# Two-layer transformer with stick-breaking, differential, sliding-window and memory attention

A Trainium2 kernel in Tile, and a series of changes to it. Each change is traced through the code, then its result is given.

The first layer splits activations and weights into high and low F32R parts, projects them with three products per term, and runs stick-breaking, differential and memory attention before an output projection. The second layer builds sliding-window keys and values, then loops over 128 query blocks that score, transpose and multiply with values at fixed step lags, while projections are issued from a `fill` list. TensorE forms the products and transposes in PSUM banks, VectorE and ScalarE handle splitting, softmax and evacuation, GpSimd takes a share of the splitting, and DMAs move tiles between DRAM and tagged SBUF pools. Tile dependencies and slot releases order the engines, and `PinnedCore` additionally keeps chosen engines, mostly TensorE, in program order.

## The inputs

The reference program's inputs, by name, type and shape:

~~~text
x: float32 [1, 2048, 1024]
mem: float32 [1, 256, 1024]
positions: int32 [1, 2048]
w_in_even: float32 [1, 1024, 3584]
w_memkv_even: float32 [1, 1024, 512]
diff_lambda_even: float32 [1, 4, 32]
diff_subln_even: float32 [1, 64]
w_out_even: float32 [1, 1024, 1024]
ln_g_even: float32 [1, 1024]
ln_b_even: float32 [1, 1024]
w_in_odd: float32 [1, 1024, 2432]
w_memkv_odd: float32 [1, 1024, 512]
sinks_odd: float32 [1, 12]
w_out_odd: float32 [1, 1024, 1024]
ln_g_odd: float32 [1, 1024]
ln_b_odd: float32 [1, 1024]
~~~

## The kernel

This version passes the check below. Parts that the changes do not touch are left out, as marked.

~~~python
import math
from contextlib import ExitStack, contextmanager
import concourse.bass as bass
import concourse.tile as tile
from concourse import mybir
F32 = mybir.dt.float32
F32R = mybir.dt.float32r
BF16 = mybir.dt.bfloat16
I32 = mybir.dt.int32
AF = mybir.ActivationFunctionType
ALU = mybir.AluOpType
AX = mybir.AxisListType
S = 2048
D = 1024
P = 128
NB = S // P
TC = 512
NT = S // TC
NEG = -1e30
ALPHA = 4.0 ** 0.25
EPS = 1e-5
LAMBDA_INIT = 0.8 - 0.6 * math.exp(-0.3 * 0)
TWO_PI = 2.0 * math.pi
# ... lines 24 to 26 left out
MAGIC = 12582912.0
GK = (7, 9, 11)
WK = (3, 6)
FT = 1
GATES_A = 3
VBLOCKS = 5
MIX = 1024
HEAD = 2
AHEAD = 2
GROUPS = ((), (), (0, 1), (2, 3), (4,), (), (), (5, 6))
EVAC_C = "A"
FILL = 0.95
SHUF_D = [4, 5, 6, 7, 0, 1, 2, 3] + list(range(8, 32))
SHUF_S = [8, 9, 10, 11, 12, 13, 14, 15, 0, 1, 2, 3, 4, 5, 6, 7] + list(range(16, 32))
class Pinned:
    def __init__(self, eng, tc):
        self.eng, self.tc = eng, tc
    def __getattr__(self, name):
        f = getattr(self.eng, name)
        def call(*a, **k):
            return self.tc.keep_in_program_order(f(*a, **k))
        return call
class PinnedCore:
    def __init__(self, nc, tc, engines=("tensor", "vector", "scalar", "gpsimd")):
        for e in ("sync", "tensor", "vector", "scalar", "gpsimd"):
            setattr(self, e, Pinned(getattr(nc, e), tc) if e in engines else getattr(nc, e))
class Net:
    def __init__(self, ctx, tc, ins, out):
# ... lines 55 to 58 left out
        self.sb = ctx.enter_context(tc.tile_pool(name="sb", bufs=1))
        self.dr = ctx.enter_context(tc.tile_pool(name="dr", bufs=1, space=bass.MemoryType.DRAM))
# ... lines 61 to 67 left out
    def phase(self, bufs, banks, side="left"):
        with ExitStack() as ctx:
            layer = {k: (n, ctx.enter_context(self.tc.tile_pool(name=self.nm("p" + k), bufs=1, side=side, reuse_waits="tile")))
                     for k, n in bufs.items()}
            if banks:
                ps = ctx.enter_context(self.tc.tile_pool(name=self.nm("pp"), bufs=1, space=bass.MemoryType.PSUM, reuse_waits="tile"))
                layer.update({"ps" + k: (n, ps) for k, n in banks.items()})
            self.layers.append(layer)
            yield
            self.layers.remove(layer)
    def pool(self, tag):
        return next((layer[tag] for layer in reversed(self.layers) if tag in layer), None)
    def t(self, tag, dt=F32, shape=None):
        width = {"big": 2048, "wo": 1024, "row": 2176, "ex": 2048, "w": 1024, "rx": 1024, "gb": 1024, "kv": 2048}.get(tag, 512)
        n, pool = self.pool(tag)
        return pool.tile([P, width] if shape is None else shape, dt, tag=tag, bufs=n, name=self.nm(tag))
    def psum(self, tag, shape=None):
        n, pool = self.pool("ps" + tag)
        return pool.tile([P, 512] if shape is None else shape, F32, tag=tag, bufs=n, name=self.nm("ps" + tag))
    def tiny(self, w=8, dt=F32, tag="tiny", bufs=12):
        return self.sb.tile([P, w], dt, tag=tag, bufs=bufs, name=self.nm(tag))
    def dma(self, out, in_, eng=None):
        out, in_ = (x.bitcast(F32) if x.dtype == F32R else x for x in (out, in_))
        (eng or self.nc.sync).dma_start(out, in_)
# ... lines 92 to 100 left out
    def consts(self):
        nc, sb = self.nc, self.sb
        self.ident = sb.tile([P, P], F32, name="ident")
        self.dma(self.ident, self.i["consts"][0])
        self.identb = sb.tile([P, P], BF16, name="identb")
        nc.vector.tensor_copy(self.identb, self.ident)
        self.mask = sb.tile([P, 3 * P + 2], BF16, name="mask")
        nc.vector.memset(self.mask[:, :2 * P], 0.0)
        nc.vector.memset(self.mask[:, 3 * P:], NEG)
        self.load_mask(3, 2)
        self.freq = sb.tile([P, 2], F32, name="freq")
        self.dma(self.freq, self.i["freq"])
        self.halfpi = sb.tile([P, 1], F32, name="halfpi")
        nc.vector.memset(self.halfpi, math.pi / 2)
        self.zero = sb.tile([P, 1], F32, name="zero")
        nc.vector.memset(self.zero, 0.0)
        self.mhalf = sb.tile([P, 8], F32, name="mhalf")
        nc.vector.memset(self.mhalf, -0.5)
        dl = self.t("c2")
        self.dma(dl[:, :128], self.i["dl"].partition_broadcast(P))
        pr = self.t("c2")[:, :64]
        dlv = dl[:, :128].rearrange("p (a b c) -> p a b c", a=2, b=2)
        nc.vector.tensor_mul(pr.rearrange("p (a c) -> p a c", a=2), dlv[:, :, 0, :], dlv[:, :, 1, :])
        sm = self.tiny(2)
        nc.vector.reduce_sum(sm, pr.rearrange("p (a c) -> p a c", a=2), axis=AX.X)
        ex = self.tiny(2)
        nc.scalar.activation(ex, sm, AF.Exp)
        self.nlam = sb.tile([P, 1], F32, name="nlam")
        nc.vector.tensor_sub(self.nlam, ex[:, 1:2], ex[:, 0:1])
        nc.vector.tensor_scalar_add(self.nlam, self.nlam, -LAMBDA_INIT)
        self.subg = sb.tile([P, 1], F32, name="subg")
        sg = self.tiny(1)
        for k in range(2):
            self.dma(sg[64 * k:64 * k + 64], self.i["subln"])
        nc.vector.tensor_scalar_mul(self.subg, sg, 1.0 - LAMBDA_INIT)
        self.nsink = sb.tile([P, 12], F32, name="nsink")
        self.dma(self.nsink, self.i["sinks"].partition_broadcast(P))
        nc.vector.tensor_scalar_mul(self.nsink, self.nsink, -1.0)
    def load_mask(self, k, place):
        t = self.t("c2")
        self.dma(t[:, :P], self.i["consts"][k])
        self.nc.vector.tensor_copy(self.mask[:, place * P:place * P + P], t[:, :P])
# ... lines 143 to 154 left out
                nc.vector.scalar_tensor_tensor(ang, n, -c, ang, ALU.mult, ALU.add)
            nc.vector.tensor_scalar(ang, ang, math.pi, -math.pi, ALU.min, ALU.max)
            nc.scalar.activation(n, ang, AF.Abs)
            sink(t, n, ang)
            yield
    def wtile(self, src):
        w, (fill,) = self.wtile_steps(src, 1, self.nc.gpsimd)
        fill()
        return w
    def wtile_steps(self, src, n, eng):
        nc = self.nc
        raw = self.t("raw" if self.pool("raw") else "w", F32, [P, 1024])
        hi, lo = self.t("w", F32R), self.t("w", F32R)
        def fill(k):
            sl = slice(k * 1024 // n, (k + 1) * 1024 // n)
            self.dma(raw[:, sl], src[:, sl])
            nc.scalar.copy(hi[:, sl], raw[:, sl])
            eng.tensor_sub(lo[:, sl], raw[:, sl], hi[:, sl].bitcast(F32))
        return (tuple(x.rearrange("p (c f) -> p c f", c=8) for x in (hi, lo)), [lambda k=k: fill(k) for k in range(n)])
    def split(self, raw, tag):
        nc = self.nc
        hi, lo = self.t(tag, F32R), self.t(tag, F32R)
        nc.scalar.copy(hi, raw)
        nc.vector.tensor_sub(lo, raw, hi.bitcast(F32))
        return hi, lo
    def load_x(self, between):
        nc = self.nc
        self.xs = []
        for t in range(NT):
            row = []
            for h in range(2):
                tag = "kv" if 2 * t + h < 3 else "qs" if t < 2 else "big"
                hi, lo = (self.t(tag, F32R, [P, 2048]) for _ in range(2))
                n = 1024 if t or h else 512
                for c in range(0, 2048, n):
                    raw = self.t("w")[:, :n]
                    self.dma(raw, self.i["xT"][t, h, :, c:c + n])
                    nc.scalar.copy(hi[:, c:c + n], raw)
                    nc.vector.tensor_sub(lo[:, c:c + n], raw, hi[:, c:c + n].bitcast(F32))
                    for f in between.get((t, h, c), ()):
                        f()
                row.append((hi, lo))
            self.xs.append(row)
    def xpart(self, t, c, k, sl=slice(0, 512)):
        v = self.xs[t][c // 4][k].rearrange("p (c t) -> p c t", c=4)
        return v[:, c % 4, sl]
    def proj_t(self, w, t):
        return self.proj_side([w], t)[0]
    def proj_side(self, ws, t):
        out = [self.psum("mm") for _ in ws]
        for c in range(8):
            for ps, w in zip(out, ws):
                for k, (a, b) in enumerate(((0, 0), (0, 1), (1, 0))):
                    self.nc.tensor.matmul(ps, w[a][:, c, :], self.xpart(t, c, b), start=(c == k == 0), stop=(c == 7 and k == 2))
        return out
    def spill_parts(self, ps, dst, t, scale=None):
        nc = self.nc
        hi = self.t("c2", F32R)
        lo = self.t("c2", F32R)
        if scale is None:
            nc.scalar.copy(hi, ps)
            nc.vector.tensor_sub(lo, ps, hi.bitcast(F32))
        else:
            nc.scalar.mul(hi, ps, scale)
            nc.vector.scalar_tensor_tensor(lo, ps, scale, hi.bitcast(F32), ALU.mult, ALU.subtract)
        self.dma(dst[0, :, t * TC:(t + 1) * TC], hi)
        self.dma(dst[1, :, t * TC:(t + 1) * TC], lo)
    def rope(self, ps, cs, sn, shuf, t):
        nc = self.nc
        sl = slice(t * TC, (t + 1) * TC)
# ... lines 225 to 227 left out
        nc.vector.stream_shuffle(sw, q, shuf)
        nc.gpsimd.tensor_mul(q, q, cs[:, sl])
        nc.vector.tensor_mul(sw, sw, sn[:, sl])
        nc.vector.tensor_add(q, q, sw)
        return q
    def layer1_proj(self):
        nc, dr = self.nc, self.dr
        W = self.i["we"]
        plain, self.nc = nc, PinnedCore(nc, self.tc, ("sync",))
        (w0, fill0), (w1, fill1) = (self.wtile_steps(W[f], 2, nc.vector) for f in (0, 3))
        ws = [w0, w1]
        fill0[0]()
        self.load_x({(0, 0, 0): fill1[:1], (0, 0, 1536): [fill0[1], fill1[1]], (1, 1, 1024): [self.consts]})
        self.nc = PinnedCore(plain, self.tc, ("tensor",))
        self.rope1 = dr.tile([2, P, S], F32, name="rope1")
        self.rope2 = dr.tile([2, P, S], F32, name="rope2")
        self.sbq = [dr.tile([2, P, S], F32R, name=f"sbq{p}") for p in range(3)]
        self.sbk = [dr.tile([2, P, S], F32R, name=f"sbk{p}") for p in range(3)]
        self.dfq = [dr.tile([2, P, S], F32R, name=f"dfq{p}") for p in range(3)]
        self.dfk = [dr.tile([2, P, S], F32R, name=f"dfk{p}") for p in range(3)]
        self.om = dr.tile([2, P, S], F32, name="om")
        self.v1 = dr.tile([NB, P, 768], F32, name="v1")
        self.silu = [dr.tile([P, S], F32, name=f"silu{f}") for f in range(6)]
        self.m1 = dr.tile([8, P, S], F32, name="m1")
        self.mq = dr.tile([2, NT, P, 2, TC], F32R, name="mq")
        mem = self.load_mem()
        kvs = self.memkv(self.i["wme"], mem, True)
        self.mk2 = dr.tile([2, P, 2, 2, 256], F32R, name="mk2")
        self.mv2 = dr.tile([P, 2, 256], F32, name="mv2")
        tables = self.rope_all()
        next(kvs)
        rows = [18, 19, 1, 4, 2, 5]
        for t in range(NT):
            pair = self.proj_side(ws, 0) if t == 0 else (self.proj_t(w, t) for w in ws)
            for ps, dst in zip(pair, (self.sbq[0], self.sbk[0])):
                self.spill_parts(ps, dst, t)
            if t == 2:
                nxt = self.wtile(W[rows[0]])
            if t == 3:
                next(kvs)
        for k, dst in enumerate((0, 1, self.sbq[1], self.sbk[1], self.sbq[2], self.sbk[2])):
            w = nxt
            for t in range(NT):
                ps = self.proj_t(w, t)
                if k < 2:
                    q = self.t("c2")
# ... lines 274 to 319 left out
    def rope_all(self):
        nc = self.nc
        def sink(dst):
            def store(t, ab, ang):
                nc.scalar.activation(ang, ang, AF.Sin)
                nc.scalar.activation(ab, ab, AF.Sin, bias=self.halfpi, scale=-1.0)
                self.dma(dst[0, :, t * TC:(t + 1) * TC], ab)
                self.dma(dst[1, :, t * TC:(t + 1) * TC], ang)
            return store
        yield from self.rope_tables(0, sink(self.rope1))
        yield from self.rope_tables(1, sink(self.rope2))
    def vtile(self, g):
# ... lines 332 to 338 left out
        return wv
    def values(self, g, ws, side):
        nc = self.nc
        wv = ws[0]
        for b in range(NB):
# ... lines 344 to 355 left out
            if b == 8:
                ws[0] = self.vtile(g + 1) if g < 2 else self.wtile(self.i["we"][9])
    def dup_parts(self, hi, lo, src, hh):
        nc = self.nc
        me, ot = slice(64 * hh, 64 * hh + 64), slice(64 - 64 * hh, 128 - 64 * hh)
        nc.scalar.copy(hi[me], src[me])
        nc.vector.tensor_sub(lo[me], src[me], hi[me].bitcast(F32))
        nc.scalar.copy(hi[ot], hi[me].bitcast(F32))
        nc.vector.tensor_copy(lo[ot], lo[me].bitcast(F32))
    def load_mem(self):
        mem = [self.t("w", F32, [P, 4, 256]) for _ in range(2)]
        for h in range(2):
            self.dma(mem[h], self.i["memT"][:, 1024 * h:1024 * h + 1024].rearrange("p (c t) -> p c t", c=4))
        return mem
    def memkv(self, W, mem, keep):
        nc = self.nc
        mk = []
        mv = self.t("mv", F32, [P, 2, 256])
        def load(f):
            w = self.t("w", F32, [P, 8, P])
            self.dma(w, W[f].rearrange("p (c f) -> p c f", c=8))
            return w
        nxt = load(0)
        for f in range(4):
            yield
            w, nxt = nxt, load(f + 1) if f < 3 else None
            if f < 2:
                ps = self.psum("mm")
                for c in range(8):
                    nc.tensor.matmul(ps[:, :256], w[:, c, :], mem[c // 4][:, c % 4, :], start=(c == 0), stop=(c == 7))
                m = self.t("w", F32R, [P, 2, 2, 256]) if keep else None
                for hh in range(2):
                    h_ = m[:, hh] if keep else self.t("c2", F32R, [P, 2, 256])
                    self.dup_parts(h_[:, 0, :], h_[:, 1, :], ps[:, :256], hh)
                    if not keep:
                        self.dma(self.mk2[f, :, hh], h_)
                mk.append(m)
            else:
                for b in range(2):
                    ps = self.psum("mm")
                    for c in range(8):
                        nc.tensor.matmul(ps[:, :P], mem[c // 4][:, c % 4, b * P:(b + 1) * P], w[:, c, :], start=(c == 0), stop=(c == 7))
                    nc.vector.tensor_copy(mv[:, b, (f - 2) * P:(f - 1) * P], ps[:, :P])
        self.mkv = mk, mv
        if not keep:
            self.dma(self.mv2, mv)
        yield
    def tblocks(self, blocks, pattern="AV"):
        ps = self.psum("tp")
        n = len(blocks)
        for j, b in enumerate(blocks):
            self.nc.tensor.transpose(ps[:, j * P:(j + 1) * P], b, self.ident)
        o = self.t("wT" if self.pool("wT") else "c2")
        self.evac(o[:, :n * P], ps[:, :n * P], pattern)
        return o
    def softmax_pair(self, z, e, n0, sink=False):
# ... lines 412 to 421 left out
        for hh in range(2):
            nc.vector.tensor_scalar_mul(e[:, hh, n0:], e[:, hh, n0:], r[:, hh:hh + 1])
    def mem_scores(self, qs, qcol, mk):
        z = self.psum("z", [P, 2, 256])
        for hh in range(2):
# ... lines 427 to 430 left out
        return e
    def mem_turn(self, e):
        return self.tblocks([e[:, hh, b * P:(b + 1) * P] for hh in range(2) for b in range(2)])
    def mem_values(self, wT, qcol, mv, pv):
        for b in range(2):
            for hh in range(2):
                self.nc.tensor.matmul(pv[64 * hh:64 * hh + 64, qcol], mv[:, b, 64 * hh:64 * hh + 64],
                                      wT[:, (2 * hh + b) * P:(2 * hh + b + 1) * P], start=(b == 0), stop=(b == 1))
    def mem_qb(self, qs, qcol, mk, mv, pv):
        self.mem_values(self.mem_turn(self.mem_scores(qs, qcol, mk)), qcol, mv, pv)
    def load_qstack(self, src, t):
        qs = self.t("qs", F32R, [P, 2, 2, 512])
        for rep in range(2):
# ... lines 444 to 459 left out
    def stick_breaking(self):
        nc = self.nc
        for p in range(3):
            ks, vp, qs = self.load_sb(p) if p else self.sb_first
            for t in range(NT - 1, -1, -1):
# ... lines 465 to 476 left out
                for qi in range(3, -1, -1):
# ... lines 478 to 483 left out
                    for c in range(qb // 4, -1, -1):
# ... lines 485 to 507 left out
                        for j in range(m // P):
                            blk = c * 4 + j
                            for hh in range(2):
                                nc.tensor.matmul(pv[64 * hh:64 * hh + 64, qcol], vp[:, blk, 64 * hh:64 * hh + 64],
                                                 wT[hh][:, j * P:(j + 1) * P],
                                                 start=(hi == n and j == 0), stop=(c == 0 and j == m // P - 1))
                mt = self.t("c2")
                nc.vector.tensor_mul(mt, pv, sl)
                self.dma(self.m1[p, :, t * TC:(t + 1) * TC], mt, nc.scalar if p == 2 and t == 0 else None)
    def differential(self):
        nc = self.nc
        self.nc = PinnedCore(nc, self.tc, ("tensor", "scalar"))
        units = [(p, k, j) for p in range(3) for k in range(2) for j in range(4)]
        self.dv, self.dsl, self.dsum, self.dpv = {}, {}, {}, {}
        rows = {}
        exps, pend, tail = [], [], []
        fill = [f for steps in self.fill for f in steps]
        total = len(fill)
        beats = 0
        def mixed(a, b):
            order = sorted([((i + 0.5) / len(a), 0, i) for i in range(len(a))] + [((i + 0.5) / len(b), 1, i) for i in range(len(b))])
            return [(a, b)[k][i] for _, k, i in order]
        def take(steps, k):
            for f in steps[:k]:
                f()
            del steps[:k]
# ... lines 534 to 587 left out
    def diff_parts(self, unit):
        p, k, j = unit
        hi = 4 * (3 - k) + 3 - j
        return ((hi, 3 - k, 3 - j, (hi + 1) * P, 0), (4 * k + j, k, j, (4 * k + j + 1) * P, (hi + 1) * P))
# ... lines 592 to 643 left out
    def diff_mix(self, unit, rows):
# ... lines 645 to 648 left out
        cf = {}
        def take(steps):
            for f in steps:
                f()
        def inverse(hh):
            cf[hh] = self.tiny(2)
            self.nc.vector.reciprocal(cf[hh], rows[unit][1][:, 2 * hh:2 * hh + 2])
        def factor(hh):
            i0, i1 = 2 * parts[0][2] + hh, 8 + 2 * parts[1][2] + hh
            self.nc.vector.scalar_tensor_tensor(cf[hh], self.dsum[p, k][:, i0:i1 + 1:i1 - i0], self.nlam, cf[hh], ALU.mult, ALU.mult)
        def mix(hh):
            x, y = rows[unit][0][2 * hh][0], rows[unit][0][2 * hh + 1][0]
            n = parts[0][3]
            self.nc.gpsimd.tensor_mul(y[:, a:n], y[:, a:n], cf[hh][:, :1].to_broadcast([P, n - a]))
            self.nc.gpsimd.tensor_add(x[:, a:n], x[:, a:n], y[:, a:n])
            pieces = [(c, min(c + MIX, 17 * P), 1) for c in range(n, 17 * P, MIX)]
            if a:
                pieces.append((0, a, 0))
            for lo, hi, w in pieces:
                def piece(lo=lo, hi=hi, w=w):
                    self.nc.vector.scalar_tensor_tensor(x[:, lo:hi], y[:, lo:hi], cf[hh][:, w:w + 1], x[:, lo:hi], ALU.mult, ALU.add)
                late[hh].append(piece)
            late[hh].pop(0)()
        late = [], []
        return [[lambda: inverse(0), lambda: factor(0), lambda: mix(0)], [lambda: take(late[0])],
                [lambda: inverse(1), lambda: factor(1), lambda: mix(1)], [lambda: take(late[1])]]
    def diff_values(self, unit, rows, tail):
        p, k, j = unit
        parts = self.diff_parts(unit)
        def turn(w, c, hh, wT):
            qb, t, qi, n, col = parts[w]
            if j == 0 and c == 0 and hh == 0:
                self.dsl[p, t] = self.load_silu(self.silu[3 + p], t)
            lo, hi = col + c * 512, col + min(n, c * 512 + 512)
            wT.append(self.tblocks([rows[unit][0][2 * hh][0][:, b:b + P] for b in range(lo, hi, P)], EVAC_C))
        def product(w, c, half, wT):
            qb, t, qi, n, col = parts[w]
            nch = (n + 511) // 512
            if j == 0 and c == 0 and half == 0:
                self.dpv[p, t] = self.psum("pv")
            pv = self.dpv[p, t]
            for i in range(2 * half, min(2 * half + 2, qb + 1 - 4 * c)):
                for hh in range(2):
                    self.nc.tensor.matmul(pv[64 * hh:64 * hh + 64, qi * P:(qi + 1) * P], self.dv[p, c][:, i, 64 * hh:64 * hh + 64],
                                          wT[hh][:, i * P:(i + 1) * P], start=(c == 0 and i == 0), stop=(4 * c + i == qb))
            if j == 3 and c == nch - 1 and half:
                self.diff_norm(p, t, self.dsum[p, k][:, 8 * w:8 * w + 8], pv, tail)
                if w == 0 and p < 2:
                    for c in ((3,) if k == 0 else (0, 1, 2)):
                        self.load_dv(p + 1, c)
        out = []
        for w in (1, 0):
            for c in range((parts[w][3] + 511) // 512):
                wT = []
                out.append(([lambda w=w, c=c, hh=hh, wT=wT: turn(w, c, hh, wT) for hh in range(2)],
                            [lambda w=w, c=c, half=half, wT=wT: product(w, c, half, wT) for half in range(2)]))
        return out
    def diff_norm(self, p, t, s0, pv, tail):
        uT = self.t("c2")
        self.nc.scalar.copy(uT, pv)
        x = {}
        def turn():
            x["tp"] = self.psum("tp")
            for j in range(4):
                self.nc.tensor.transpose(x["tp"][:, j * P:(j + 1) * P], uT[:, j * P:(j + 1) * P], self.ident)
        def copy():
            x["u"] = self.t("c2")
            self.nc.scalar.copy(x["u"], x.pop("tp"))
# ... lines 717 to 739 left out
    def filler(self):
# ... lines 741 to 747 left out
        def wsplit(h, k):
            w = wo[h, k] = self.t("wo", F32R, [P, 2, 512])
            self.nc.scalar.copy(w[:, 0, :], raws[k])
            (self.nc.vector if h else self.nc.gpsimd).tensor_sub(w[:, 1, :], raws[k], w[:, 0, :].bitcast(F32))
        def load(f):
            if f < len(blocks):
                h, tb = blocks[f]
                m = self.t("mp", F32, [P, 5, P])
                for k, (a, b) in ((0, (0, 3)), (3, (6, 8))):
                    self.dma(m[:, k:k + b - a], self.m1[a:b, :, tb * P:(tb + 1) * P].rearrange("f p t -> p f t"))
                parts[f] = m
        def resid(f):
            h, tb = blocks[f]
            res[f] = self.t("rx", F32, [P, 512])
            self.dma(res[f], i["x"][tb, :, 512 * h:512 * h + 512])
        def split(f):
            if f < len(blocks):
                m = parts[f]
                mh, ml = self.t("mp", F32R, [P, 5, P]), self.t("mp", F32R, [P, 5, P])
                self.nc.scalar.copy(mh, m)
                self.nc.gpsimd.tensor_sub(ml, m, mh.bitcast(F32))
                parts[f] = mh, ml
# ... lines 770 to 781 left out
        for f in range(len(blocks)):
# ... lines 783 to 789 left out
            else:
                yield [r, s, *p, l, e]
    def memory(self, mk, mv):
        chunks = [(f, t) for f in range(2) for t in range(NT)]
        got = {}
        def load(k):
            got[k] = self.t("w", F32R, [P, 2, 512])
            self.dma(got[k], self.mq[chunks[k][0], chunks[k][1]])
# ... lines 798 to 800 left out
        for u in range(34):
# ... lines 802 to 818 left out
            yield
    def load_wo(self, wsrc, tiles, raws, pattern, copy):
        w = []
        for c in tiles:
# ... lines 823 to 825 left out
            copy(wt[:, 0, :], raw)
            eng = self.nc.gpsimd if self.turn("wo", pattern) == "P" else self.nc.vector
            eng.tensor_sub(wt[:, 1, :], raw, wt[:, 0, :].bitcast(F32))
            w.append(wt)
        return w
    def out_mm(self, mp, w, hs):
        ps = self.psum("mm")
        n = len(w)
        k = 0
        for c, a, b in [(c, 0, b) for c in range(n) for b in range(2)] + [(c, 1, 0) for c in range(n)]:
            self.nc.tensor.matmul(ps, mp[a][:, c, :], w[c][:, b, hs], start=(k == 0), stop=(k == 3 * n - 1))
            k += 1
        return ps
    def out_proj(self, w, msrc, spans, res, alpha, lng, lnb, tbs, ahead):
        nc = self.nc
        spans_n = sum(b - a for a, b in spans)
        ins = {}
        def load(k):
            tb = tbs[k]
            m, r = self.t("m", F32, [P, spans_n, P]), self.t("rx")
            c = 0
            for a, b in spans:
                self.dma(m[:, c:c + b - a], msrc[a:b, :, tb * P:(tb + 1) * P].rearrange("f p t -> p f t"))
                c += b - a
            self.dma(r, res[tb])
            ins[k] = m, r
# ... lines 852 to 856 left out
        for k, tb in enumerate(tbs):
            if k and k + ahead - 1 < len(tbs):
                load(k + ahead - 1)
            m, r = ins.pop(k)
            mp = mh, ml = self.t("mp", F32R, [P, spans_n, P]), self.t("mp", F32R, [P, spans_n, P])
            self.nc.scalar.copy(mh, m)
            nc.gpsimd.tensor_sub(ml, m, mh.bitcast(F32))
            st = self.tiny(12, tag="st", bufs=2)
            for h in range(2):
                hs = slice(h * 512, h * 512 + 512)
                ps = self.out_mm(mp, w, hs)
                if alpha is None:
                    nc.vector.tensor_add(r[:, hs], r[:, hs], ps)
                else:
                    nc.vector.scalar_tensor_tensor(r[:, hs], r[:, hs], alpha, ps, ALU.mult, ALU.add)
                nc.vector.bn_stats(st[:, 6 * h:6 * h + 6], r[:, hs])
            mvr = self.tiny(2)
# ... lines 874 to 886 left out
    def join(self, tail):
        nc, i = self.nc, self.i
        self.nc = PinnedCore(nc, self.tc, ("tensor",))
        self.x2 = self.dr.tile([NB, P, D], F32, name="x2")
# ... lines 891 to 942 left out
        self.nc = nc
    def qstack_head(self, qs, src, hh, eng):
        me, ot = slice(64 * hh, 64 * hh + 64), slice(64 - 64 * hh, 128 - 64 * hh)
        self.nc.scalar.copy(qs[me], src[me])
        eng.tensor_sub(qs[ot], src[me], qs[me].bitcast(F32))
    def qstack_from(self, src, eng):
        qs = self.t("qs", F32R, [P, 2, 512])
        for hh in range(2):
            self.qstack_head(qs[:, hh, :], src, hh, eng)
        return qs
    def rope2_chunk(self, ps, cs, scale, n=P, eng=None):
        nc = self.nc
        eng = eng or nc.gpsimd
# ... lines 956 to 962 left out
        return q
    def load_silu(self, src, t):
        sl = self.t("sl")
        self.dma(sl, src[:, t * TC:(t + 1) * TC])
        return sl
    def swa_scores(self, qb, head, qs, qcol, ks):
# ... lines 969 to 978 left out
        for hh in range(2):
            nc.vector.tensor_tensor_reduce(e[:, hh, n0:], z[:, hh, n0:], self.mask[:, P + n0:3 * P], -1.0, self.nsink[:, head + hh:head + hh + 1],
                                           ALU.add, ALU.min, nmx[:, hh:hh + 1])
        nc.vector.tensor_copy(e[:, :, ns], self.nsink[:, head:head + 2])
        for hh in range(2):
            nc.scalar.activation(e[:, hh, ns:], e[:, hh, ns:], AF.Exp, bias=nmx[:, hh:hh + 1], scale=-1.0, accum_out=s[:, hh:hh + 1])
        nc.vector.reciprocal(r, s)
        nc.vector.memset(e[:, :, ns], 0.0)
        for hh in range(2):
            if hh:
                nc.scalar.mul(e[:, hh, ns:], e[:, hh, ns:], r[:, hh:hh + 1])
            else:
                nc.vector.tensor_scalar_mul(e[:, hh, ns:], e[:, hh, ns:], r[:, hh:hh + 1])
        return e
    def swa_turn(self, qb, e):
        return self.tblocks([e[:, hh, b * P:(b + 1) * P] for hh in range(2) for b in range(qb == 0, 2)], "AVA")
    def swa_values(self, qb, wT, qcol, vg, pv):
        nb = 2 - (qb == 0)
        for i in range(nb):
            blk = qb - nb + 1 + i
            for hh in range(2):
                j = hh * nb + i
                self.nc.tensor.matmul(pv[64 * hh:64 * hh + 64, qcol], vg[blk // 4][:, blk % 4, :], wT[:, j * P:(j + 1) * P],
                                      start=(i == 0), stop=(i == nb - 1))
    def gates(self, W, dst, om=None, m1=None, order=None, ws=None):
        nc = self.nc
        ws = {} if ws is None else ws
        order = order or [(f, t) for f in range(8) for t in range(NT)]
        done = {}
        def load(k):
            if om is not None and k < len(order) and order[k][0] >= 6:
                f, t = order[k]
                done[f, t] = self.t("c2")
                self.dma(done[f, t], om[f - 6, :, t * TC:(t + 1) * TC])
        for k, (f, t) in enumerate(order):
            if f not in ws:
                ws[f] = self.wtile(W[f])
            sl = slice(t * TC, (t + 1) * TC)
            load(k + AHEAD)
            ps = self.proj_t(ws[f], t)
            sg = self.t("c2")
            nc.scalar.activation(sg, ps, AF.Sigmoid)
            nc.vector.tensor_mul(sg, ps, sg)
            if (f, t) in done:
                nc.vector.tensor_mul(sg, sg, done.pop((f, t)))
                self.dma(m1[f, :, sl], sg)
            else:
                self.dma(dst[f][:, sl], sg)
            yield
    def layer2_kv(self):
        nc, dr = self.nc, self.dr
        self.nc = PinnedCore(nc, self.tc, ("tensor",))
        self.k2 = [dr.tile([64, 2, S], F32R, name=f"k2_{g}") for g in range(3)]
        self.v2 = [dr.tile([NT, P, 256], F32, name=f"v2_{g}") for g in range(3)]
        def values(g, t, vt):
            tp = self.psum("tp")
            for j in range(4):
                self.nc.tensor.transpose(tp[:, j * 64:(j + 1) * 64], vt[:64, j * P:(j + 1) * P], self.ident[:64, :64])
            v = self.t("c2")
            nc.vector.tensor_copy(v[:, :256], tp[:, :256])
            self.dma(self.v2[g][t], v[:, :256])
        old = None
        ws = [self.wtile(self.i["wo"][g]) for g in range(3)]
        for t in range(NT):
            sl = slice(t * TC, (t + 1) * TC)
            cs = self.t("cs", F32, [P, 2, 512])
            self.dma(cs[:64], self.rope2[:, :64, sl].rearrange("k p t -> p k t"))
            for g in range(3):
                ps = self.proj_t(ws[g], t)
                vt = self.t("c2")
                nc.vector.tensor_copy(vt[:64], ps[64:])
                r = self.rope2_chunk(ps, cs, 1.0, 64)
                hi = self.t("c2", F32R)
                nc.scalar.copy(hi[:64], r[:64])
                nc.vector.tensor_sub(r[:64].bitcast(F32R), r[:64], hi[:64].bitcast(F32))
                self.dma(self.k2[g][:, 0, sl], hi[:64])
                self.dma(self.k2[g][:, 1, sl], r[:64])
                if old:
                    values(*old)
                old = g, t, vt
        values(*old)
        self.nc = nc
    def layer2(self):
        nc = self.nc
        self.nc = PinnedCore(nc, self.tc, ("tensor",))
        W = self.i["wo"]
# ... lines 1065 to 1070 left out
        def queries(i):
            f, t = order[i]
            got = {}
            def part(n):
                if n == 0:
                    got["ps"] = self.psum("mm")
                w = weights(f)
                for c in (2 * n, 2 * n + 1):
                    for k, (a, b) in enumerate(((0, 0), (0, 1), (1, 0))):
                        self.nc.tensor.matmul(got["ps"], w[a][:, c, :], self.xpart(t, c, b), start=(c == 0 and k == 0),
                                              stop=(c == 7 and k == 2))
                if n == 3:
                    eng = nc.gpsimd if i else nc.vector
                    if f < 6:
                        q = self.rope2_chunk(got["ps"], cs.pop(i), 0.125, eng=eng)
                    else:
                        q = self.t("c2")
                        nc.scalar.mul(q, got["ps"], 0.125)
                    qss[i] = self.qstack_from(q, eng)
                    if i % 4 == 1 and f < 7:
                        weights(f + 1)
                    if i == 29:
                        wts[8] = self.wtile(W[18])
                    if i == 29:
                        raws = [x[:, 1024 * h:1024 * h + 1024] for x in (self.t("big"), self.t("big")) for h in range(2)]
                        out.extend(self.load_wo(self.i["wouto"], range(8), raws * 2, "P", nc.scalar.copy))
            return [lambda n=n: part(n) for n in range(4)]
# ... lines 1098 to 1112 left out
        cs = {}
        def load_cs(i):
            f, t = order[i]
            if f < 6:
                cs[i] = self.t("cs", F32, [P, 2, 512])
                self.dma(cs[i], self.rope2[:, :, t * TC:(t + 1) * TC].rearrange("k p t -> p k t"))
        def load_k(i):
            f, t = order[i]
            if f < 6:
                ks[f, t] = self.t("kc", F32R, [P, 2, 640])
                lo = 0 if t else P
                for h in range(2):
                    self.dma(ks[f, t][64 * h:64 * h + 64, :, lo:], self.k2[f // 2][:, :, t * TC - P + lo:(t + 1) * TC])
            elif i % 4 == 0:
                ks[f] = self.t("kc", F32R, [P, 2, 2, 256])
                self.dma(ks[f], self.mk2[f - 6])
        def load_v(i):
            f, t = order[i]
            if f < 6:
                vs[f, t] = self.t("vg", F32, [P, 4, 64])
                self.dma(vs[f, t], self.v2[f // 2][t].rearrange("p (j d) -> p j d", j=4))
            elif i % 4 == 0:
                vs[f] = self.t("vg", F32, [P, 2, P])
                self.dma(vs[f], self.mv2[:, :, (f - 6) * P:(f - 5) * P])
            if i < 30:
                sls[i] = self.load_silu(self.silu2[f], t)
        cols = [slice(qi * P, (qi + 1) * P) for qi in range(4)]
        fill = [(4 * (i - 1) + n - 5, f) for i in range(2, 32) for n, f in enumerate(queries(i))]
        fill += [(122 + n, f) for n, f in enumerate(gate(30) + gate(31))]
        load_cs(0)
        load_cs(1)
        load_k(0)
        load_v(0)
        for f in queries(0) + queries(1):
            f()
        for u in range(128 + 5):
            if u < 128:
                i, qi = u // 4, u % 4
                f, t = order[i]
                if f < 6:
                    es[u] = self.swa_scores(4 * t + qi, 2 * f, qss[i], cols[qi], ks[f, t])
                else:
                    es[u] = self.mem_scores(qss[i], cols[qi], ks[f])
            while fill and fill[0][0] <= u:
                fill.pop(0)[1]()
            if u % 4 == 0 and u < 124:
                load_k(u // 4 + 1)
                if u < 120:
                    load_cs(u // 4 + 2)
            if u >= 5:
                i, qi = (u - 5) // 4, (u - 5) % 4
                f, t = order[i]
                if qi == 0:
                    pvs[i] = self.psum("pv")
                if f < 6:
                    v = {t_: vs.get((f, t_)) for t_ in (t - 1, t)}
                    self.swa_values(4 * t + qi, wTs.pop(u - 5), cols[qi], v, pvs[i])
                else:
                    self.mem_values(wTs.pop(u - 5), cols[qi], vs[f], pvs[i])
                if qi == 3:
                    mt = sls.pop(i)
                    nc.vector.tensor_mul(mt, pvs.pop(i), mt)
                    self.dma(self.m2[f, :, t * TC:(t + 1) * TC], mt, nc.scalar if i > 29 else None)
            if 3 <= u < 128 + 3:
                f, t = order[(u - 3) // 4]
                wTs[u - 3] = self.swa_turn(4 * t + (u - 3) % 4, es.pop(u - 3)) if f < 6 else self.mem_turn(es.pop(u - 3))
            if u % 4 == 3 and u < 124:
                load_v(u // 4 + 1)
        self.nc = nc
        return out
    def run(self):
        nc, dr, i = self.nc, self.dr, self.i
        with self.phase({"kv": 6, "qs": 2}, {}):
            with self.phase({"big": 8, "w": 13, "c2": 9, "mv": 2}, {"mm": 3, "z": 2, "tp": 2, "pv": 1}):
                self.layer1_proj()
            right = ExitStack()
# ... lines 1189 to 1191 left out
        self.rp = dr.tile([NB, P, D], F32, name="rp")
        self.silu2 = [dr.tile([P, S], F32, name=f"silu2_{f}") for f in range(8)]
        self.m2 = dr.tile([8, P, S], F32, name="m2")
        with self.phase({"c2": 3, "sl": 2}, {}):
# ... lines 1196 to 1199 left out
            with self.phase({"big": 16}, {}):
                with self.phase({"w": 4, "raw": 1}, {"mm": 5, "tp": 3}):
                    with self.phase({"ex": 1, "m": 2, "mp": 4, "rx": 5, "gb": 2}, {}):
                        self.join(tail)
                    with self.phase({"w": 6, "cs": 2, "c2": 7}, {}):
                        self.layer2_kv()
                        for _ in self.gates(i["wo"][11:19], self.silu2, order=[(f, t) for f in range(2, 7) for t in range(NT)] + [(7, 3), (7, 0)]):
                            pass
                with self.phase({"w": 4, "raw": 1, "cs": 2, "e": 4, "wT": 4, "kc": 2, "qs": 2, "vg": 4},
                                {"mm": 2, "z": 3, "tp": 2, "pv": 1}):
                    self.load_mask(2, 1)
                    w = self.layer2()
                with self.phase({"gb": 2, "m": 3, "mp": 5, "rx": 6}, {"mm": 8}):
                    tbs = [4 * t + q for t in (3, 0, 1, 2) for q in range(3, -1, -1)]
                    self.nc = PinnedCore(nc, self.tc, ("tensor",))
                    for tb, r in self.out_proj(w, self.m2, ((0, 8),), self.x2, ALPHA, i["ln_go"], i["ln_bo"], tbs, 3):
                        n = D // 2 if tb == tbs[-1] else D
                        for c in range(0, D, n):
                            self.dma(self.out[tb][:, c:c + n], r[:, c:c + n], nc.scalar if c else None)
def build(tc, ins, out):
    with ExitStack() as ctx:
# ... lines 1221 to 1223 left out
def layout(inputs):
    import numpy as np
    a = {k: np.asarray(v) for k, v in inputs.items()}
    def tiles(w):
        k, n = w.shape
        return np.ascontiguousarray(w.reshape(k // P, P, n // P, P).transpose(2, 1, 0, 3).reshape(n // P, P, -1))
    x = a["x"][0]
    we, wo = a["w_in_even"][0], a["w_in_odd"][0]
    cq, ck, cv, cm, cg = (wo[:, s:e] for s, e in ((0, 768), (768, 960), (960, 1152), (1152, 1408), (1408, 2432)))
    kv = np.concatenate([np.concatenate([ck[:, 64 * g:64 * g + 64], cv[:, 64 * g:64 * g + 64]], 1) for g in range(3)], 1)
    q, k = np.arange(P)[:, None], np.arange(P)[None, :]
    consts = np.stack([np.eye(P), np.where(k < q, 0.0, NEG), np.where(k > q, 0.0, NEG), np.where(k <= q, 0.0, NEG)]).astype(np.float32)
    freq = np.zeros((P, 2), np.float32)
    for col, per, half in ((0, 32, 4), (1, 64, 8)):
        f = np.exp(-(np.arange(half, dtype=np.float32) / np.float32(half)) * np.float32(math.log(500000.0)))
        for r in range(P):
            if r % per < 2 * half:
                freq[r, col] = -f[r % per] if r % per < half else f[r % per - half]
# ... lines 1242 to 1263 left out
def kernel(**inputs):
# ... lines 1265 to 1268 left out
    for name, arr in layout(inputs).items():
        arrays[f"in_{name}_dram"] = arr
        args[name] = nc.dram_tensor(f"in_{name}_dram", arr.shape, mybir.dt.from_np(arr.dtype), kind="ExternalInput").ap()
    out = nc.dram_tensor("out_0_dram", (NB, P, D), F32, kind="ExternalOutput").ap()
# ... lines 1273 to 1277 left out
~~~

## The check

Each version is built for the chip and then run in the instruction-level simulator with its race detector on. The run must end, and the outputs must be finite and agree with the reference within bounds. A version can fail by a data race (a PSUM bank conflict among them), a semaphore race, a deadlock, NaN or inf, wrong values, a read of memory that it has not written, or a refusal by the build. The simulator fills memory that was never written with NaN and refuses most reads of bytes that still belong to an earlier tile. Tile gives a tile its slot at its first write; tiles of one tag take their slots in the order in which the code first writes them, while other ready work may be reordered; a deadlock over slots is found when the kernel is built.

## Change 1, to the kernel above

~~~diff
--- before.py
+++ after.py
@@ -32,6 +32,8 @@
 VBLOCKS = 5
 MIX = 1024
 HEAD = 2
+LAG = 1
+TQ = 1
 AHEAD = 2
 GROUPS = ((), (), (0, 1), (2, 3), (4,), (), (), (5, 6))
 EVAC_C = "A"
@@ -158,26 +160,20 @@
             sink(t, n, ang)
             yield
     def wtile(self, src):
-        w, (fill,) = self.wtile_steps(src, 1, self.nc.gpsimd)
-        fill()
-        return w
-    def wtile_steps(self, src, n, eng):
         nc = self.nc
         raw = self.t("raw" if self.pool("raw") else "w", F32, [P, 1024])
+        self.dma(raw, src)
         hi, lo = self.t("w", F32R), self.t("w", F32R)
-        def fill(k):
-            sl = slice(k * 1024 // n, (k + 1) * 1024 // n)
-            self.dma(raw[:, sl], src[:, sl])
-            nc.scalar.copy(hi[:, sl], raw[:, sl])
-            eng.tensor_sub(lo[:, sl], raw[:, sl], hi[:, sl].bitcast(F32))
-        return (tuple(x.rearrange("p (c f) -> p c f", c=8) for x in (hi, lo)), [lambda k=k: fill(k) for k in range(n)])
+        nc.scalar.copy(hi, raw)
+        nc.gpsimd.tensor_sub(lo, raw, hi.bitcast(F32))
+        return (hi.rearrange("p (c f) -> p c f", c=8), lo.rearrange("p (c f) -> p c f", c=8))
     def split(self, raw, tag):
         nc = self.nc
         hi, lo = self.t(tag, F32R), self.t(tag, F32R)
         nc.scalar.copy(hi, raw)
         nc.vector.tensor_sub(lo, raw, hi.bitcast(F32))
         return hi, lo
-    def load_x(self, between):
+    def load_x(self, then):
         nc = self.nc
         self.xs = []
         for t in range(NT):
@@ -191,22 +187,21 @@
                     self.dma(raw, self.i["xT"][t, h, :, c:c + n])
                     nc.scalar.copy(hi[:, c:c + n], raw)
                     nc.vector.tensor_sub(lo[:, c:c + n], raw, hi[:, c:c + n].bitcast(F32))
-                    for f in between.get((t, h, c), ()):
-                        f()
                 row.append((hi, lo))
             self.xs.append(row)
+            if t == 0:
+                then()
     def xpart(self, t, c, k, sl=slice(0, 512)):
         v = self.xs[t][c // 4][k].rearrange("p (c t) -> p c t", c=4)
         return v[:, c % 4, sl]
     def proj_t(self, w, t):
-        return self.proj_side([w], t)[0]
-    def proj_side(self, ws, t):
-        out = [self.psum("mm") for _ in ws]
+        ps = self.psum("mm")
+        k = 0
         for c in range(8):
-            for ps, w in zip(out, ws):
-                for k, (a, b) in enumerate(((0, 0), (0, 1), (1, 0))):
-                    self.nc.tensor.matmul(ps, w[a][:, c, :], self.xpart(t, c, b), start=(c == k == 0), stop=(c == 7 and k == 2))
-        return out
+            for a, b in ((0, 0), (0, 1), (1, 0)):
+                self.nc.tensor.matmul(ps, w[a][:, c, :], self.xpart(t, c, b), start=(k == 0), stop=(k == 23))
+                k += 1
+        return ps
     def spill_parts(self, ps, dst, t, scale=None):
         nc = self.nc
         hi = self.t("c2", F32R)
@@ -233,11 +228,9 @@
     def layer1_proj(self):
         nc, dr = self.nc, self.dr
         W = self.i["we"]
+        ws = [self.wtile(W[0])]
         plain, self.nc = nc, PinnedCore(nc, self.tc, ("sync",))
-        (w0, fill0), (w1, fill1) = (self.wtile_steps(W[f], 2, nc.vector) for f in (0, 3))
-        ws = [w0, w1]
-        fill0[0]()
-        self.load_x({(0, 0, 0): fill1[:1], (0, 0, 1536): [fill0[1], fill1[1]], (1, 1, 1024): [self.consts]})
+        self.load_x(lambda: ws.append(self.wtile(W[3])))
         self.nc = PinnedCore(plain, self.tc, ("tensor",))
         self.rope1 = dr.tile([2, P, S], F32, name="rope1")
         self.rope2 = dr.tile([2, P, S], F32, name="rope2")
@@ -250,6 +243,7 @@
         self.silu = [dr.tile([P, S], F32, name=f"silu{f}") for f in range(6)]
         self.m1 = dr.tile([8, P, S], F32, name="m1")
         self.mq = dr.tile([2, NT, P, 2, TC], F32R, name="mq")
+        self.consts()
         mem = self.load_mem()
         kvs = self.memkv(self.i["wme"], mem, True)
         self.mk2 = dr.tile([2, P, 2, 2, 256], F32R, name="mk2")
@@ -258,9 +252,8 @@
         next(kvs)
         rows = [18, 19, 1, 4, 2, 5]
         for t in range(NT):
-            pair = self.proj_side(ws, 0) if t == 0 else (self.proj_t(w, t) for w in ws)
-            for ps, dst in zip(pair, (self.sbq[0], self.sbk[0])):
-                self.spill_parts(ps, dst, t)
+            for w, dst in zip(ws, (self.sbq[0], self.sbk[0])):
+                self.spill_parts(self.proj_t(w, t), dst, t)
             if t == 2:
                 nxt = self.wtile(W[rows[0]])
             if t == 3:
@@ -513,7 +506,7 @@
                                                  start=(hi == n and j == 0), stop=(c == 0 and j == m // P - 1))
                 mt = self.t("c2")
                 nc.vector.tensor_mul(mt, pv, sl)
-                self.dma(self.m1[p, :, t * TC:(t + 1) * TC], mt, nc.scalar if p == 2 and t == 0 else None)
+                self.dma(self.m1[p, :, t * TC:(t + 1) * TC], mt, nc.scalar if p == 2 and t < TQ else None)
     def differential(self):
         nc = self.nc
         self.nc = PinnedCore(nc, self.tc, ("tensor", "scalar"))
@@ -832,9 +825,10 @@
         ps = self.psum("mm")
         n = len(w)
         k = 0
-        for c, a, b in [(c, 0, b) for c in range(n) for b in range(2)] + [(c, 1, 0) for c in range(n)]:
-            self.nc.tensor.matmul(ps, mp[a][:, c, :], w[c][:, b, hs], start=(k == 0), stop=(k == 3 * n - 1))
-            k += 1
+        for c in range(n):
+            for a, b in ((0, 0), (0, 1), (1, 0)):
+                self.nc.tensor.matmul(ps, mp[a][:, c, :], w[c][:, b, hs], start=(k == 0), stop=(k == 3 * n - 1))
+                k += 1
         return ps
     def out_proj(self, w, msrc, spans, res, alpha, lng, lnb, tbs, ahead):
         nc = self.nc
@@ -860,7 +854,7 @@
             m, r = ins.pop(k)
             mp = mh, ml = self.t("mp", F32R, [P, spans_n, P]), self.t("mp", F32R, [P, spans_n, P])
             self.nc.scalar.copy(mh, m)
-            nc.gpsimd.tensor_sub(ml, m, mh.bitcast(F32))
+            self.nc.gpsimd.tensor_sub(ml, m, mh.bitcast(F32))
             st = self.tiny(12, tag="st", bufs=2)
             for h in range(2):
                 hs = slice(h * 512, h * 512 + 512)
@@ -1206,7 +1200,7 @@
                         for _ in self.gates(i["wo"][11:19], self.silu2, order=[(f, t) for f in range(2, 7) for t in range(NT)] + [(7, 3), (7, 0)]):
                             pass
                 with self.phase({"w": 4, "raw": 1, "cs": 2, "e": 4, "wT": 4, "kc": 2, "qs": 2, "vg": 4},
-                                {"mm": 2, "z": 3, "tp": 2, "pv": 1}):
+                                {"mm": 2, "z": 2, "tp": 2, "pv": 2}):
                     self.load_mask(2, 1)
                     w = self.layer2()
                 with self.phase({"gb": 2, "m": 3, "mp": 5, "rx": 6}, {"mm": 8}):
~~~

The change loads each weight in one piece through `wtile`, calls `consts` after `load_x`, projects the first two weights one after the other, reorders the products in `out_mm`, and gives `layer2` two `z` and two `pv` banks. Two things are to be checked: whether the 13 `w` slots suffice with `wtile(W[3])` issued inside `load_x`, and whether two `z` banks sustain the score pipeline of `layer2`.

In the first phase `raw` also comes from tag `w`. `wtile(W[0])` takes three slots, time chunk 0 takes four pieces of 512 columns and two of 1024, and `wtile(W[3])` takes three: 12 of 13 even if none returns. Each raw piece is read by one scalar copy and one subtraction, whose outputs exactly fill six `kv`, two `qs` and eight `big` slots, so raw slots return. Four weight tiles remain. `load_mem` adds two, `load(0)` one, `wtile(W[rows[0]])` three, and the step at `t == 3` adds a weight and `m`: 12. The slots suffice.

In `layer2`, the two `tensor_tensor_reduce` calls move a sliding-window `z` bank into `e`. Score u takes the bank of u-2. Its four `e` slots hold u-3 to u, because block u-4 was transposed in step u-1, earlier in TensorE's pinned order. Values at u-5 precede the turn at u-3, so two of four `wT` slots are live. Each of these waits points to earlier work, and 2 + 2 + 2 + 2 banks fill PSUM's eight.

Verdict: it passes the check.

Result: the version passed the check.

## Change 2, to the kernel above

~~~diff
--- before.py
+++ after.py
@@ -33,7 +33,7 @@
 MIX = 1024
 HEAD = 2
 AHEAD = 2
-GROUPS = ((), (), (0, 1), (2, 3), (4,), (), (), (5, 6))
+GROUPS = ((), (), (0, 1), (2, 3), (4,), (), (), (), (5, 6))
 EVAC_C = "A"
 FILL = 0.95
 SHUF_D = [4, 5, 6, 7, 0, 1, 2, 3] + list(range(8, 32))
@@ -107,7 +107,7 @@
         self.mask = sb.tile([P, 3 * P + 2], BF16, name="mask")
         nc.vector.memset(self.mask[:, :2 * P], 0.0)
         nc.vector.memset(self.mask[:, 3 * P:], NEG)
-        self.load_mask(3, 2)
+        self.load_mask(2, 2)
         self.freq = sb.tile([P, 2], F32, name="freq")
         self.dma(self.freq, self.i["freq"])
         self.halfpi = sb.tile([P, 1], F32, name="halfpi")
@@ -670,8 +670,9 @@
                 late[hh].append(piece)
             late[hh].pop(0)()
         late = [], []
-        return [[lambda: inverse(0), lambda: factor(0), lambda: mix(0)], [lambda: take(late[0])],
-                [lambda: inverse(1), lambda: factor(1), lambda: mix(1)], [lambda: take(late[1])]]
+        i0, f0, m0, l0 = lambda: inverse(0), lambda: factor(0), lambda: mix(0), lambda: take(late[0])
+        i1, f1, m1, l1 = lambda: inverse(1), lambda: factor(1), lambda: mix(1), lambda: take(late[1])
+        return [[i0, f0, m0], [l0, i1, f1, m1], [], [l1]]
     def diff_values(self, unit, rows, tail):
         p, k, j = unit
         parts = self.diff_parts(unit)
@@ -991,7 +992,7 @@
                 nc.vector.tensor_scalar_mul(e[:, hh, ns:], e[:, hh, ns:], r[:, hh:hh + 1])
         return e
     def swa_turn(self, qb, e):
-        return self.tblocks([e[:, hh, b * P:(b + 1) * P] for hh in range(2) for b in range(qb == 0, 2)], "AVA")
+        return self.tblocks([e[:, hh, b * P:(b + 1) * P] for hh in range(2) for b in range(qb == 0, 2)], "AAV")
     def swa_values(self, qb, wT, qcol, vg, pv):
         nb = 2 - (qb == 0)
         for i in range(nb):
@@ -1205,8 +1206,8 @@
                         self.layer2_kv()
                         for _ in self.gates(i["wo"][11:19], self.silu2, order=[(f, t) for f in range(2, 7) for t in range(NT)] + [(7, 3), (7, 0)]):
                             pass
-                with self.phase({"w": 4, "raw": 1, "cs": 2, "e": 4, "wT": 4, "kc": 2, "qs": 2, "vg": 4},
-                                {"mm": 2, "z": 3, "tp": 2, "pv": 1}):
+                with self.phase({"w": 4, "raw": 1, "cs": 2, "e": 4, "wT": 3, "kc": 2, "qs": 2, "vg": 4, "mt": 1},
+                                {"mm": 2, "z": 2, "tp": 2, "pv": 2}):
                     self.load_mask(2, 1)
                     w = self.layer2()
                 with self.phase({"gb": 2, "m": 3, "mp": 5, "rx": 6}, {"mm": 8}):
~~~

The change loads `consts` row 2 into mask place 2, respaces the `diff_mix` steps and `GROUPS`, alters an evacuation pattern, and resizes the `layer2` pools. Two things are to be checked: whether row 2 of `consts` as built in `layout` is the mask that readers of place 2 need, and whether three `wT` slots and two `z` banks suffice for the lags in the `layer2` loop.

`layout` still stacks four rows: identity, `k < q`, `k > q` and `k <= q`. `self.load_mask(2, 2)` therefore writes the `k > q` row into columns 256 to 383 of `self.mask`, and `self.load_mask(2, 1)` later writes the same row into columns 128 to 255. `swa_scores` adds `self.mask[:, P + n0:3 * P]`, whose last 128 columns cover the query's own block. That block must keep keys up to q. With row 2 it keeps only keys above q: query 0 sees keys 1 to 127 of the future and loses itself, and query 127 sees none. The softmax weights, and hence the second layer's values, are wrong.

The pools do not stop this. Score u reuses the `z` bank of u-2, which is drained into one of four `e` slots. A `wT` tile is written at lag 3 and read at lag 5; values precede the turn in a step, so two of three slots are live. The loop therefore runs to its end and delivers finite but wrong attention outputs.

Verdict: it gives wrong values.

Result: the version gave wrong values.

~~~text
output 0 (1, 2048, 1024): relative error 5.602e-01 (under 2e-2 is asked for); farthest at (0, 1355, 559): -15.277868270874023 for 38.17549514770508
~~~

## Change 3, to the kernel above

This one passes the check and is taken as given; a later change starts from it.

~~~diff
--- before.py
+++ after.py
@@ -33,7 +33,7 @@
 MIX = 1024
 HEAD = 2
 AHEAD = 2
-GROUPS = ((), (), (0, 1), (2, 3), (4,), (), (), (5, 6))
+GROUPS = ((), (), (0, 1), (2, 3), (4,), (), (), (), (5, 6))
 EVAC_C = "A"
 FILL = 0.95
 SHUF_D = [4, 5, 6, 7, 0, 1, 2, 3] + list(range(8, 32))
@@ -107,7 +107,7 @@
         self.mask = sb.tile([P, 3 * P + 2], BF16, name="mask")
         nc.vector.memset(self.mask[:, :2 * P], 0.0)
         nc.vector.memset(self.mask[:, 3 * P:], NEG)
-        self.load_mask(3, 2)
+        self.load_mask(2, 2)
         self.freq = sb.tile([P, 2], F32, name="freq")
         self.dma(self.freq, self.i["freq"])
         self.halfpi = sb.tile([P, 1], F32, name="halfpi")
@@ -670,8 +670,9 @@
                 late[hh].append(piece)
             late[hh].pop(0)()
         late = [], []
-        return [[lambda: inverse(0), lambda: factor(0), lambda: mix(0)], [lambda: take(late[0])],
-                [lambda: inverse(1), lambda: factor(1), lambda: mix(1)], [lambda: take(late[1])]]
+        i0, f0, m0, l0 = lambda: inverse(0), lambda: factor(0), lambda: mix(0), lambda: take(late[0])
+        i1, f1, m1, l1 = lambda: inverse(1), lambda: factor(1), lambda: mix(1), lambda: take(late[1])
+        return [[i0, f0, m0], [l0, i1, f1, m1], [], [l1]]
     def diff_values(self, unit, rows, tail):
         p, k, j = unit
         parts = self.diff_parts(unit)
@@ -991,7 +992,7 @@
                 nc.vector.tensor_scalar_mul(e[:, hh, ns:], e[:, hh, ns:], r[:, hh:hh + 1])
         return e
     def swa_turn(self, qb, e):
-        return self.tblocks([e[:, hh, b * P:(b + 1) * P] for hh in range(2) for b in range(qb == 0, 2)], "AVA")
+        return self.tblocks([e[:, hh, b * P:(b + 1) * P] for hh in range(2) for b in range(qb == 0, 2)], "AAV")
     def swa_values(self, qb, wT, qcol, vg, pv):
         nb = 2 - (qb == 0)
         for i in range(nb):
@@ -1207,7 +1208,7 @@
                             pass
                 with self.phase({"w": 4, "raw": 1, "cs": 2, "e": 4, "wT": 4, "kc": 2, "qs": 2, "vg": 4},
                                 {"mm": 2, "z": 3, "tp": 2, "pv": 1}):
-                    self.load_mask(2, 1)
+                    self.load_mask(1, 1)
                     w = self.layer2()
                 with self.phase({"gb": 2, "m": 3, "mp": 5, "rx": 6}, {"mm": 8}):
                     tbs = [4 * t + q for t in (3, 0, 1, 2) for q in range(3, -1, -1)]
@@ -1232,7 +1233,7 @@
     cq, ck, cv, cm, cg = (wo[:, s:e] for s, e in ((0, 768), (768, 960), (960, 1152), (1152, 1408), (1408, 2432)))
     kv = np.concatenate([np.concatenate([ck[:, 64 * g:64 * g + 64], cv[:, 64 * g:64 * g + 64]], 1) for g in range(3)], 1)
     q, k = np.arange(P)[:, None], np.arange(P)[None, :]
-    consts = np.stack([np.eye(P), np.where(k < q, 0.0, NEG), np.where(k > q, 0.0, NEG), np.where(k <= q, 0.0, NEG)]).astype(np.float32)
+    consts = np.stack([np.eye(P), np.where(k > q, 0.0, NEG), np.where(k <= q, 0.0, NEG)]).astype(np.float32)
     freq = np.zeros((P, 2), np.float32)
     for col, per, half in ((0, 32, 4), (1, 64, 8)):
         f = np.exp(-(np.arange(half, dtype=np.float32) / np.float32(half)) * np.float32(math.log(500000.0)))
~~~

## Change 4, on top of change 3

~~~diff
--- before.py
+++ after.py
@@ -861,7 +861,7 @@
             m, r = ins.pop(k)
             mp = mh, ml = self.t("mp", F32R, [P, spans_n, P]), self.t("mp", F32R, [P, spans_n, P])
             self.nc.scalar.copy(mh, m)
-            nc.gpsimd.tensor_sub(ml, m, mh.bitcast(F32))
+            self.nc.gpsimd.tensor_sub(ml, m, mh.bitcast(F32))
             st = self.tiny(12, tag="st", bufs=2)
             for h in range(2):
                 hs = slice(h * 512, h * 512 + 512)
@@ -986,13 +986,10 @@
         nc.vector.reciprocal(r, s)
         nc.vector.memset(e[:, :, ns], 0.0)
         for hh in range(2):
-            if hh:
-                nc.scalar.mul(e[:, hh, ns:], e[:, hh, ns:], r[:, hh:hh + 1])
-            else:
-                nc.vector.tensor_scalar_mul(e[:, hh, ns:], e[:, hh, ns:], r[:, hh:hh + 1])
+            nc.vector.tensor_scalar_mul(e[:, hh, ns:], e[:, hh, ns:], r[:, hh:hh + 1])
         return e
     def swa_turn(self, qb, e):
-        return self.tblocks([e[:, hh, b * P:(b + 1) * P] for hh in range(2) for b in range(qb == 0, 2)], "AAV")
+        return self.tblocks([e[:, hh, b * P:(b + 1) * P] for hh in range(2) for b in range(qb == 0, 2)], "AVA")
     def swa_values(self, qb, wT, qcol, vg, pv):
         nb = 2 - (qb == 0)
         for i in range(nb):
~~~

The change scales both heads of `e` in `swa_scores` on the vector engine, returns the `swa_turn` pattern to "AVA", and issues the `ml` subtraction through `self.nc`. Two things are to be checked: whether both halves of `e` are normalised by their own column of `r` before `swa_turn` reads them, and whether `self.nc.gpsimd` keeps a feasible order whenever `out_proj` resumes.

The Exp over `e[:, hh, ns:]` accumulates into `s[:, hh:hh + 1]`, one column per head, and `nc.vector.reciprocal(r, s)` follows. `memset(e[:, :, ns], 0.0)` clears the sink column once it has entered the sum. The loop then scales `e[:, 0, ns:]` by column 0 of `r` and `e[:, 1, ns:]` by column 1, disjoint ranges written once each. The Trainium skill (VectorE: DVE Perf Modes) says that the DRAIN does not make a same-engine read after write safe and that a semaphore removes the stale read; the tracked accesses to `r` and `e` supply it. `swa_turn` reads `e` three steps later, so both halves are normalised.

`run` sets `PinnedCore(nc, self.tc, ("tensor",))` before the generator's first step, and `join` opens with the same list, which leaves `gpsimd` as the plain engine. Program order would be feasible as well: the subtraction needs the DMA of `m`, the copy one line above, and an `mp` slot. Each trip takes two of four or five slots, so it reuses slots of trip k-2 or earlier, whose `out_mm` calls stand earlier. No wait points forward.

Verdict: it passes the check.

Result: the version passed the check.

## Change 5, on top of change 1

~~~diff
--- before.py
+++ after.py
@@ -979,10 +979,7 @@
         nc.vector.reciprocal(r, s)
         nc.vector.memset(e[:, :, ns], 0.0)
         for hh in range(2):
-            if hh:
-                nc.scalar.mul(e[:, hh, ns:], e[:, hh, ns:], r[:, hh:hh + 1])
-            else:
-                nc.vector.tensor_scalar_mul(e[:, hh, ns:], e[:, hh, ns:], r[:, hh:hh + 1])
+            nc.vector.tensor_scalar_mul(e[:, hh, ns:], e[:, hh, ns:], r[:, hh:hh + 1])
         return e
     def swa_turn(self, qb, e):
         return self.tblocks([e[:, hh, b * P:(b + 1) * P] for hh in range(2) for b in range(qb == 0, 2)], "AVA")
@@ -1139,7 +1136,30 @@
         load_v(0)
         for f in queries(0) + queries(1):
             f()
-        for u in range(128 + 5):
+        for u in range(128 + 4):
+            while fill and fill[0][0] <= u:
+                fill.pop(0)[1]()
+            if u % 4 == 0 and u < 124:
+                load_k(u // 4 + 1)
+                if u < 120:
+                    load_cs(u // 4 + 2)
+            if u > 3:
+                i, qi = (u - 4) // 4, (u - 4) % 4
+                f, t = order[i]
+                if qi == 0:
+                    pvs[i] = self.psum("pv")
+                if f < 6:
+                    v = {t_: vs.get((f, t_)) for t_ in (t - 1, t)}
+                    self.swa_values(4 * t + qi, wTs.pop(u - 4), cols[qi], v, pvs[i])
+                else:
+                    self.mem_values(wTs.pop(u - 4), cols[qi], vs[f], pvs[i])
+                if qi == 3:
+                    mt = self.t("mt")
+                    nc.vector.tensor_mul(mt, pvs.pop(i), sls.pop(i))
+                    self.dma(self.m2[f, :, t * TC:(t + 1) * TC], mt, nc.scalar if i > 29 else None)
+            if 2 < u < 131:
+                f, t = order[(u - 3) // 4]
+                wTs[u - 3] = self.swa_turn(4 * t + (u - 3) % 4, es.pop(u - 3)) if f < 6 else self.mem_turn(es.pop(u - 3))
             if u < 128:
                 i, qi = u // 4, u % 4
                 f, t = order[i]
@@ -1147,29 +1167,6 @@
                     es[u] = self.swa_scores(4 * t + qi, 2 * f, qss[i], cols[qi], ks[f, t])
                 else:
                     es[u] = self.mem_scores(qss[i], cols[qi], ks[f])
-            while fill and fill[0][0] <= u:
-                fill.pop(0)[1]()
-            if u % 4 == 0 and u < 124:
-                load_k(u // 4 + 1)
-                if u < 120:
-                    load_cs(u // 4 + 2)
-            if u >= 5:
-                i, qi = (u - 5) // 4, (u - 5) % 4
-                f, t = order[i]
-                if qi == 0:
-                    pvs[i] = self.psum("pv")
-                if f < 6:
-                    v = {t_: vs.get((f, t_)) for t_ in (t - 1, t)}
-                    self.swa_values(4 * t + qi, wTs.pop(u - 5), cols[qi], v, pvs[i])
-                else:
-                    self.mem_values(wTs.pop(u - 5), cols[qi], vs[f], pvs[i])
-                if qi == 3:
-                    mt = sls.pop(i)
-                    nc.vector.tensor_mul(mt, pvs.pop(i), mt)
-                    self.dma(self.m2[f, :, t * TC:(t + 1) * TC], mt, nc.scalar if i > 29 else None)
-            if 3 <= u < 128 + 3:
-                f, t = order[(u - 3) // 4]
-                wTs[u - 3] = self.swa_turn(4 * t + (u - 3) % 4, es.pop(u - 3)) if f < 6 else self.mem_turn(es.pop(u - 3))
             if u % 4 == 3 and u < 124:
                 load_v(u // 4 + 1)
         self.nc = nc
@@ -1199,7 +1196,7 @@
                         self.layer2_kv()
                         for _ in self.gates(i["wo"][11:19], self.silu2, order=[(f, t) for f in range(2, 7) for t in range(NT)] + [(7, 3), (7, 0)]):
                             pass
-                with self.phase({"w": 4, "raw": 1, "cs": 2, "e": 4, "wT": 4, "kc": 2, "qs": 2, "vg": 4},
+                with self.phase({"w": 4, "raw": 1, "cs": 2, "e": 4, "wT": 3, "kc": 2, "qs": 2, "vg": 4, "mt": 1},
                                 {"mm": 2, "z": 2, "tp": 2, "pv": 2}):
                     self.load_mask(2, 1)
                     w = self.layer2()
~~~

The change moves scoring behind the values and the turn in each `layer2` step, shortens the value lag to four, scales both heads on the vector engine, and writes products to a new `mt` tile. Two things are to be checked: whether the two `qs` slots can be freed when `fill` steps precede that step's scores, and whether `sls`, `wTs` and `vs` entries are ready and still held at the new lag.

Part 3 of `queries(i)` has stamp 4(i-1)+3-5 = 4i-6 and writes `qss[i]`. Of two `qs` slots it needs that of `qss[i-2]`, whose last scores are steps 4i-6 and 4i-5, both behind that fill in the code. The writers, `scalar.copy` and `tensor_sub`, are unpinned and can wait while other work issues. Pinned TensorE work through step 4i-5 is products for queries i and i+1, values to 4i-9, turns to 4i-8 and the scores themselves. The `mm` bank for i+1 comes from i-1, whose stack needs only score 4i-9. `qss[i]` is first read at step 4i, so the slot frees.

`wTs[v]` is written at step v+3 and read at v+4, within three slots. `sls[i]` is loaded at 4i-1 and read at 4i+7, ahead of that step's load for i+2, so two `sl` slots hold. Four `vg` slots cover chunks i-1 to i+2. Gate stamps start at 122, and `fill` now heads the step: six entries precede chunk 30's product at 127 and up to ten can precede chunk 31's at 131. Before the change up to eleven could precede chunk 31's at 132, so the two `gate` lists, if equally long, hold at most five entries each and still fit.

Verdict: it passes the check.

Result: the version passed the check.

## Change 6, to the kernel above

~~~diff
--- before.py
+++ after.py
@@ -250,6 +250,7 @@
         self.silu = [dr.tile([P, S], F32, name=f"silu{f}") for f in range(6)]
         self.m1 = dr.tile([8, P, S], F32, name="m1")
         self.mq = dr.tile([2, NT, P, 2, TC], F32R, name="mq")
+        self.consts()
         mem = self.load_mem()
         kvs = self.memkv(self.i["wme"], mem, True)
         self.mk2 = dr.tile([2, P, 2, 2, 256], F32R, name="mk2")
@@ -258,9 +259,8 @@
         next(kvs)
         rows = [18, 19, 1, 4, 2, 5]
         for t in range(NT):
-            pair = self.proj_side(ws, 0) if t == 0 else (self.proj_t(w, t) for w in ws)
-            for ps, dst in zip(pair, (self.sbq[0], self.sbk[0])):
-                self.spill_parts(ps, dst, t)
+            for w, dst in zip(ws, (self.sbq[0], self.sbk[0])):
+                self.spill_parts(self.proj_t(w, t), dst, t)
             if t == 2:
                 nxt = self.wtile(W[rows[0]])
             if t == 3:
~~~

The change adds a `consts` call in `layer1_proj` while the one passed to `load_x` remains, and projects the first time chunk with one `proj_t` per weight. Two things are to be checked: whether `consts` can run twice with its persistent `sb` tiles getting slots and every reader seeing written data, and whether each `proj_t` result for chunk 0 is spilled to its own destination before its `mm` bank is reused.

The first `consts` call runs inside `load_x` at key `(1, 1, 1024)`, the second after the `mq` tile. Pool `sb` has `bufs=1`, so the second `ident`, `mask` and their like need the first ones' slots. Between the calls stand the rest of `load_x` and the DRAM tile declarations, which read none of them. All accesses to the first set, such as the copy into `identb`, lie in the first call and wait on nothing later, so the slots return. The attributes then name the second set, written in full: the mask's 386 columns come from memsets of 0 to 255 and 384 to 385 and `load_mask` of 256 to 383. Three `c2` tiles of nine and three `tiny` tiles of twelve serve each call.

For chunk 0, `zip` pairs `w0` with `self.sbq[0]` and `w1` with `self.sbk[0]`. Each `proj_t` takes one of three `mm` banks and 24 products, with one start and one stop. `spill_parts` reads the bank by copy and subtraction before storing both parts. The fourth projection reuses the first bank after these reads, so no result is overwritten.

Verdict: it passes the check.

Result: the version passed the check.
